# A change to a kernel

A Trainium2 kernel in raw Bass. Each change is traced through the code before it is run; then its result is given, and at the end why.

## The inputs

From the reference program:

~~~python
D_MODEL = 2048
BATCH = 1
SEQ = 256
DEPTH = 1
CHUNK = 64
EPS = 1e-6
S5_GROUPS = 32
S5_GROUP_DIM = 16
S5_WIDTH = S5_GROUPS * S5_GROUP_DIM
S5_STATE = 64
S5_DT_MIN = 1e-3
S5_DT_MAX = 1e-1
HG_HEADS = 6
HG_DK = 128
HG_DV = 128
HG_KEY_WIDTH = HG_HEADS * HG_DK
HG_WIDTH = HG_HEADS * HG_DV
ML_HEADS = 4
ML_DH = 192
ML_WIDTH = ML_HEADS * ML_DH
ML_CONV = 4
MIX_WIDTH = S5_WIDTH + HG_WIDTH + ML_WIDTH
N_BRANCH = 3
FFN_DIM = 5632
FFN_CONV = 3
IN_WIDTHS = (S5_WIDTH,
             HG_KEY_WIDTH, HG_KEY_WIDTH,
             HG_WIDTH, HG_WIDTH,
             ML_WIDTH, ML_WIDTH, ML_WIDTH,
             ML_HEADS, ML_HEADS,
             N_BRANCH * D_MODEL)
IN_TOTAL = 12040
_first_inputs = first_inputs
_narrow_inputs = first_inputs
MLA_HEADS = 8
Q_LORA = 512
KV_LORA = 512
QK_NOPE = 128
QK_ROPE = 64
V_DIM = 128
ROPE_THETA = 10000.0
Q_BLOCK = 128
DIL_HEADS = 8
DIL_DIM = 128
DIL_PATTERNS = ((128, 1), (512, 4), (2048, 16))
DIL_BLOCK = 64
N_BRANCH_2 = 2
def setup_inputs(seed=0):
    out = dict(first_inputs(seed))
    for name, value in second_inputs(seed + 1).items():
        if name != "x":
            out[name + "_2"] = value
    return out
def setup_inputs(seed=0):
    import zlib
    import numpy as np
    out = dict(_drawn_inputs(seed))
    spreads = {}
    factors = {'g_mix_2': 8.0,
     'b_gate_2': 8.0,
     'g_cq_2': 8.0,
     'w_uq_2': 8.0,
     'g_ckv_2': 8.0,
     'w_ukv_2': 6.286,
     'g_q_nope_2': 8.0,
     'g_q_rope_2': 8.0,
     'g_k_nope_2': 8.0,
     'g_k_rope_2': 8.0,
     'g_q_dil_2': 64.0,
     'g_k_dil_2': 64.0,
     'w_o_mla_2': 6.285,
     'g_ffn_2': 29.765}
    for name, (base, spread) in spreads.items():
        noise = np.random.default_rng([zlib.crc32(name.encode()), seed]).standard_normal(out[name].shape)
        drawn = base * np.exp(spread * noise) if base else spread * noise
        out[name] = __import__('jax').numpy.asarray(drawn.astype(out[name].dtype))
    for name, factor in factors.items():
        out[name] = (out[name] * factor).astype(out[name].dtype)
    return out
~~~

## The kernel

This version passes the check below. Parts that the changes do not touch are left out, as marked.

~~~python
from contextlib import ExitStack
import numpy as np
import concourse.bass as bass
from concourse import mybir
F32 = mybir.dt.float32
R32 = mybir.dt.float32r
I32 = mybir.dt.int32
ALU = mybir.AluOpType
ACT = mybir.ActivationFunctionType
AX = mybir.AxisListType
P = 128
T = 256
# ... lines 13 to 25 left out
ML = 4
# ... lines 27 to 55 left out
for _h in range(ML):
# ... lines 57 to 84 left out
        before, free = self.consumed[s].value(), self.drained[s].value()
# ... lines 86 to 88 left out
            self.lowered[s].add()
        if drained:
            self.drained[s].add()
        return s, self.landed[s].value(), before, self.consumed[s].value(), free
    def enter(self, i, turns=1, drained=1, split=0):
        self.turns = turns
        for counts, per in ((self.landed, 16), (self.rounded, split), (self.lowered, split),
                            (self.consumed, 1), (self.drained, drained)):
            for c in counts:
                c.enter(i, per * turns)
    def leave(self, n):
        self.pos += (n - 1) * self.turns * RING
        for c in self.landed + self.rounded + self.lowered + self.consumed + self.drained:
            c.leave(n)
    def skip(self, n, drained=True, split=False):
        for _ in range(n):
            self.next(drained, split)
    def token_flags(self, odd):
        return [(q < 2) == odd for q in range(RING)]
    def token_banks(self, odd):
        return [(self.pos + q) % RING for q, kept in enumerate(self.token_flags(odd)) if kept]
    def skip_tokens(self, groups):
        for g in range(groups):
            for kept in self.token_flags(g % 2 == 1):
                self.next(kept, True)
    def all_drained(self):
        return [(c.sem, c.value()) for c in self.drained]
def build(nc, t, out):
    with ExitStack() as ctx:
        def sb(name, shape, dt=F32):
            return ctx.enter_context(nc.sbuf_tensor(name, shape, dt))
        def alias(name, base, shape, at=0, more=0):
            return nc.alloc_sbuf_tensor_at(name, shape, R32, offset=base + at * T * 4 + more)
        ring = sb("ring", [P, RING, UNIT])
        ring_base = nc.sbuf_base - RING * UNIT * 4
        xT = sb("xT", [P, KT, T])
        hT = sb("hT", [P, KT, T])
        hT_base = nc.sbuf_base - KT * T * 4
        vec = sb("vec", [P, VCOLS])
        cst = sb("cst", [P, 3, P])
        pick = sb("pick", [P, 3, 2 * HEADS - 1])
        w_if = sb("w_if", [P, KT, 32 + ML])
        ones = sb("ones", [P, P])
        acol = sb("acol", [P, TB, ML])
        lb = sb("lb", [P, 4, HG])
        s5c = sb("s5c", [P, 16, S5_STATES])
        s5p = sb("s5p", [P, S5_STEPS, 2, S5_STATES])
        small = sb("small", [P, 2, 8])
        xms = sb("xms", [P, T])
        xrs = sb("xrs", [P, T])
        xtmp = sb("xtmp", [P, T])
        sb("arena_pad", [P, -nc.sbuf_base % 128 // 4])
        ARENA = nc.sbuf_bytes_remaining // 4 // 16 * 16
        arena = sb("arena", [P, ARENA])
        arena_base = nc.sbuf_base - ARENA * 4
        def tiles(at, n):
            assert at + n * T <= ARENA, (at + n * T, ARENA)
            return arena[:, at:at + n * T].rearrange("p (k t) -> p k t", t=T)
        w_low = alias("w_low", ring_base, [P, RING, UNIT])
        w_high = alias("w_high", arena_base, [P, RING, UNIT], 94, W_SHIFT)
        mix_high, mix_low = (alias(f"mix_{n}", arena_base, [P, KT, T], a) for n, a in (("high", 46), ("low", 62)))
        in2_early = alias("in2_early", hT_base, [P, 8, 2, T])
        in2_mid = alias("in2_mid", arena_base, [P, 3, 2, T], 88)
        in2_next = alias("in2_next", arena_base, [P, 1, 2, T], 127)
        in2_late = alias("in2_late", arena_base, [P, KT - LATE, 2, T], 44)
        in2 = [part[:, k] for part, n in ((in2_early, 8), (in2_mid, 3), (in2_next, 1), (in2_late, KT - LATE))
               for k in range(n)]
        in2_high, in2_low = [x[:, 0] for x in in2], [x[:, 1] for x in in2]
        out_both = alias("out_both", arena_base, [P, 2, KT + 2, T], 28)
        out2_both = alias("out2_both", arena_base, [P, 2, KT, T], 18)
        out_high, out_low, out2_high, out2_low = out_both[:, 0], out_both[:, 1], out2_both[:, 0], out2_both[:, 1]
        y_high, y_low = alias("y_high", arena_base, [P, 12, T], 4), alias("y_low", arena_base, [P, M_TILES, T], 0)
        u_high = alias("u_high", hT_base, [P, S5_TILES, T])
        y2_high, y2_low = alias("y2_high", arena_base, [P, KT, T], 66), alias("y2_low", arena_base, [P, 26, T], 0)
        up_early, up_late = alias("up_early", hT_base, [P, 8, 2, T]), alias("up_late", arena_base, [P, 8, 2, T], 78)
        ups = [part[:, k] for part in (up_early, up_late) for k in range(8)]
        acts_both = alias("acts_both", arena_base, [P, 2, FF_TILES, T], 0)
        acts_low, acts_high = acts_both[:, 0], acts_both[:, 1]
        MT = tiles(0, M_TILES)
        VN = arena[:, 34 * T:46 * T].rearrange("p (b h c) -> p b h c", b=TB, c=P)
# ... lines 169 to 175 stand in the diff
        HK, HPR, HX1 = tiles(W, 6), tiles(W + 6 * T, 6), tiles(W + 12 * T, 6)
        HX0, HF, HQ = MT[:, CX0:CX0 + 6], MT[:, F0:F0 + 6], MT[:, Q0:Q0 + 6]
        PD = tiles(W + 18 * T, 6)
        PO = arena[:, W + 24 * T:W + 27 * T].rearrange("p (h c) -> p h c", h=HG)
        hmask = arena[:, W + 33 * T:W + 37 * T].bitcast(I32).rearrange("p (l c) -> p l c", l=8)
        HO, HSQ = HX1, HX0
        SR = tiles(W, S5_STATES)
        SI = tiles(OG0 * T, S5_STATES)
        turn_c, turn_s = tiles(W + 16 * T, 4), tiles(W + 20 * T, 4)
        tmp_r, tmp_i = tiles(W + 24 * T, 4), tiles(W + 28 * T, 4)
        GA = tiles(W + 33 * T, 4)
        powers = arena[:, 90 * T:94 * T].rearrange("p (j n a) -> p j n a", j=4, a=S5_SIDE)
        ACTS = tiles(0, FF_TILES)
        cv = tiles(127 * T, 4)
        sum2, square2 = arena[:, 129 * T:130 * T], arena[:, 130 * T:131 * T]
        final_rs, mix2_rs = arena[:, 52 * T:53 * T], arena[:, 53 * T:54 * T]
        P2 = tiles(0, 26)
        VD = arena[:, 26 * T:34 * T].rearrange("p (b h c) -> p b h c", b=TB, c=P)
        G2 = tiles(34 * T, 32)
        QN, QR, KN = tiles(66 * T, 8), tiles(74 * T, 4), tiles(78 * T, 8)
        VM = arena[:, 86 * T:94 * T].rearrange("p (b h c) -> p b h c", b=TB, c=P)
        LSQ, LMS, LRS = tiles(78 * T, 4), tiles(82 * T, 1), tiles(83 * T, 1)
        SQ, MS, RS = tiles(94 * T, 8), tiles(102 * T, 8), tiles(110 * T, 8)
        band = tiles(118 * T, 6)
        CQ, CKV, KR = P2[:, 0:4], P2[:, 4:8], P2[:, 8:10]
        QD, KD = P2[:, 10:18], P2[:, 18:26]
        OA = P2[:, 0:8]
        ES = [SQ[:, 0:2], SQ[:, 2:4]]
        PS = [SQ[:, 4:6], SQ[:, 6:8]]
        BS = [RS[:, 0:2], RS[:, 2:4]]
        bank = [ctx.enter_context(nc.psum_tensor(f"bank{i}", [P, 2, T], F32)) for i in range(8)]
        bank_row = [b[:].rearrange("p a t -> p (a t)") for b in bank]
        def sem(name):
            return ctx.enter_context(nc.semaphore(name))
        landed = [sem(f"unit_landed{s}") for s in range(RING)]
        rounded = [sem(f"unit_rounded{s}") for s in range(RING)]
        lowered = [sem(f"unit_lowered{s}") for s in range(RING)]
        consumed = [sem(f"unit_consumed{s}") for s in range(RING)]
        drained = [sem(f"bank_drained{s}") for s in range(RING)]
        x_landed = [sem(f"x_landed{g}") for g in range(4)]
        gain_landed, vec_landed, cst_landed = sem("mix_norm_landed"), sem("vec_landed"), sem("cst_landed")
        start_rounded, start_lowered = sem("start_rounded"), sem("start_lowered")
        start_squared, start_summed = sem("start_squared"), sem("start_squares_summed")
        factor_turned, mix_done, h_normed = sem("token_factor_turned"), sem("mix_function_done"), sem("h_normalised")
        hmask_landed, band_landed, x_stored = sem("hmask_landed"), sem("band_landed"), sem("x_stored")
        ones_set = sem("ones_set")
        dve_chain, act_chain = sem("dve_chain"), sem("act_chain")
        norm_squared, norm_summed = sem("norm_squared"), sem("norm_summed")
        norm_mean, norm_rooted, norm_done = sem("norm_mean"), sem("norm_rooted"), sem("norm_done")
        norm_rows, norm_spread = sem("norm_rows_ready"), sem("norm_rows_spread")
        conv_ready, conv_act, qk_ready = sem("ml_conv_ready"), sem("ml_conv_act"), sem("ml_qk_ready")
        if_summed, rows_abs, rows_log, rows_ready, rows_thr = (sem("ml_if_summed"), sem("ml_rows_abs"),
                                                               sem("ml_rows_log"), sem("ml_rows_ready"),
                                                               sem("ml_rows_threshold"))
        cast_done, cast_taken = sem("ml_broadcast_done"), sem("ml_broadcast_taken")
        ml_scored, ml_arg, ml_exp, ml_p = sem("ml_scored"), sem("ml_arg"), sem("ml_exp"), sem("ml_p")
        ml_den_taken = sem("ml_den_taken")
        ml_den, ml_rden, ml_num, ml_h = sem("ml_den"), sem("ml_rden"), sem("ml_num"), sem("ml_h")
        ml_done = sem("ml_done")
        hg_x, hg_scored, hg_taken, hg_out, hg_kept = (sem("hg_x"), sem("hg_scored"), sem("hg_taken"),
                                                      sem("hg_out"), sem("hg_kept"))
        hg_done = sem("hg_done")
        lb_arg, lb_exp = sem("hg_bound_arg"), sem("hg_bound_exp")
        s5_arg, s5_fn = sem("s5_arg"), sem("s5_function")
        s5_fed, s5_in, s5_states = sem("s5_fed"), sem("s5_input_kept"), sem("s5_states")
        s5_scaled, s5_tabled = sem("s5_input_scaled"), sem("s5_turns_made")
        s5_pre, s5_gelu = sem("s5_pre"), sem("s5_gelu")
        s5_gate, s5_done = sem("s5_gate"), sem("s5_done")
        silu_pair, ff_done, conv_made = sem("silu_pair"), sem("ff_act_done"), sem("ff_conv_made")
        half_copied = sem("ff_low_half_copied")
        x_normed, gains_made = sem("x_normalised"), sem("mix2_gains_made")
        raw_squared2, raw_summed2 = sem("raw_squared_with_gain"), sem("raw_squares_with_gain_summed")
        merged_rounded, merged_lowered = sem("merged_rounded"), sem("merged_lowered")
        y_rounded, y_lowered = sem("y_rounded"), sem("y_lowered")
        y2_rounded, y2_lowered = sem("y2_rounded"), sem("y2_lowered")
        raw_rounded, raw_lowered = sem("raw_rounded"), sem("raw_lowered")
        raw_squared, raw_summed = sem("raw_squared"), sem("raw_squares_summed")
        acts_rounded, acts_lowered = sem("acts_rounded"), sem("acts_lowered")
        last_acts_lowered = sem("last_acts_lowered")
        down_drained = [sem(f"down_drained{b}") for b in range(2)]
        at_scored, at_max, at_exp, at_p = sem("at_scored"), sem("at_max"), sem("at_exp"), sem("at_p")
        at_turned, at_pt, at_out, at_kept = sem("at_turned"), sem("at_pt"), sem("at_out"), sem("at_kept")
        at_bias, at_sum = sem("at_bias"), sem("at_biased")
        block = ctx.enter_context(nc.Block())
        def v(name, n=0, rows_=P):
            c = VAT[name] + n
            return vec[0:rows_, c:c + 1]
        def all_tiles(sq, n):
            return [[(ones[:], sq[:, k]) for k in range(n)]]
        def picked(h, part=0):
            return pick[:, part, HEADS - 1 - h:2 * HEADS - 1 - h]
# ... lines 267 to 274 stand in the diff
            X_NORM,
            dict(src=HH, sq=MSQ, rows=ML, n=ML_DH, groups=[
                [(picked(h, 1 + a // 64 if b - a < P else 0), MSQ[:, k]) for k, a, b, _ in PIECES[h]]
                for h in range(ML)]),
            dict(src=HO, sq=HSQ, rows=HG, groups=each_tile(HSQ, HG), n=P),
            X_NORM,
            X_NORM,
            X_NORM,
            dict(src=CQ, sq=LSQ, ms=LMS, rs=LRS, groups=all_tiles(LSQ, 4), n=512),
            dict(src=CKV, sq=LSQ, ms=LMS, rs=LRS, groups=all_tiles(LSQ, 4), n=512),
            dict(src=KR, sq=SQ[:, 0:2], ms=MS[:, 0:1], rs=RS[:, 0:1], n=64,
                 groups=[[(blk32, SQ[:, 0]), (blk32, SQ[:, 1])]]),
            dict(src=QD, sq=SQ, rows=HEADS, groups=each_tile(SQ, HEADS), n=P),
            dict(src=KD, sq=SQ, rows=HEADS, groups=each_tile(SQ, HEADS), n=P),
            dict(src=QN, sq=SQ, rows=HEADS, groups=each_tile(SQ, HEADS), n=P),
            dict(src=QR, sq=SQ[:, 0:4], ms=MS[:, 0:2], rs=RS[:, 0:2], n=64,
                 groups=[[(blk32, SQ[:, g]), (blk32, SQ[:, 2 + g])] for g in range(2)]),
            dict(src=KN, sq=SQ, rows=HEADS, groups=each_tile(SQ, HEADS), n=P),
            X_NORM,
        ]
        @block.sync
        def _(sp):
            units = Units(landed, rounded, lowered, consumed, drained)
            gains = VAT["mix_norm"] + KT
            def load_x(g):
                sp.dma_start(xT[:, 4 * g:4 * g + 4], t["xT"][:, 4 * g:4 * g + 4]).then_inc(x_landed[g], 16)
            def load(src, cols=UNIT):
                s, _, before, _, _ = units.next(False)
                if not isinstance(before, int) or before > 0:
                    sp.wait_ge(consumed[s], before)
                sp.dma_start(ring[:, s, 0:cols], src).then_inc(landed[s], 16)
            def stream(src, rounds, cols=UNIT):
                with sp.Fori(0, rounds) as i:
                    units.enter(i, drained=0)
                    for j in range(RING):
                        load(src[i * RING + j], cols)
                units.leave(rounds)
            w = t["w_mix"]
            sp.dma_start(vec[:, 0:gains], t["vec"][:, 0:gains]).then_inc(gain_landed, 16)
            load_x(0)
            load(w[0])
            for g in range(1, 4):
                load_x(g)
            load(w[1])
            sp.dma_start(vec[:, gains:], t["vec"][:, gains:]).then_inc(vec_landed, 16)
            for j in range(2, RING):
                load(w[j])
            sp.dma_start(cst[:], t["cst"]).then_inc(cst_landed, 16)
            sp.dma_start(pick[:], t["pick"]).then_inc(cst_landed, 16)
            sp.dma_start(w_if[:], t["w_if"]).then_inc(cst_landed, 16)
            sp.dma_start(hmask, t["hmask"]).then_inc(hmask_landed, 16)
            for j in range(RING, 10):
                load(w[j])
            stream(w[10:46], 9)
            load(t["w_qk"][0], 8 * ML_DH)
            load(t["w_gates"][0])
            load(t["w_qk"][1], 8 * ML_DH)
            for j in range(1, 4):
                load(t["w_gates"][j])
            stream(t["w_gates"][4:24], 5)
            for half in range(2):
                load(t["s5_b"][half], S5_TILES * P)
                load(t["w_gates"][24 + 2 * half])
                load(t["w_gates"][25 + 2 * half])
            stream(t["w_gates"][28:44], 4)
            for j in (44, 45):
                load(t["w_gates"][j])
            load(t["s5_c"], 2 * S5_STATES * S5_ROWS)
            load(t["w_gates"][46])
            load(t["w_glu"][0])
            load(t["w_gates"][47])
            stream(t["w_branch"], 4)
            stream(t["w_out"], 4)
            stream(t["w_up"], 22)
            stream(t["w_down"], 16, DOWN * P)
            stream(t["w_in2"][0:24], 6)
            for j in (24, 25):
                load(t["w_in2"][j])
            stream(t["w_in2"][26:34], 2)
            for j in range(3):
# ... lines 355 to 371 left out
        def _(pe):
# ... lines 373 to 377 left out
            def mm(o, lhsT, rhs, first=True, last=True):
                return nc.tensor.matmul(o, lhsT, rhs, start=first, stop=last)
# ... lines 380 to 421 left out
                        last = mm(bank[s][:, 0], w_low[:, s, c], pairs[k][:, 0], False, k == KT - 1)
                    return last
                return body
            def project_split(high, low, waits=None, at=0):
                def body(s):
                    for k in range(KT):
                        if waits:
                            waits(k)
                        last = mm3(bank[at + s][:, 0], s, k, high[k], low[k], k == 0, k == KT - 1)
                    return last
                return body
            merges = [0]
            def merged_out(both):
                n = merges[0]
                merges[0] += 1
                def waits(k):
                    pe.wait_ge(merged_lowered, KT * n + k + 1)
                pairs = [both[:, :, k] for k in range(KT)]
                unit_split(project_pairs(pairs, waits))
                for j in range(3):
                    unit_split(project_pairs(pairs))
                rounds_split(3, project_pairs(pairs))
            def project(s):
                for k in range(KT):
                    last = mm(bank[s][:, 0], ring[:, s, k * P:(k + 1) * P], hT[:, k], k == 0, k == KT - 1)
                return last
            def tokens(odd, high, low):
                banks = units.token_banks(odd)
                for s in banks:
                    pe.wait_ge(drained[s], units.drained[s].value())
                for q, kept in enumerate(units.token_flags(odd)):
                    s, _, _, _, _ = units.next(kept, True)
                    pe.wait_ge(lowered[s], units.lowered[s].value())
                    for b in range(TB):
                        o, tok = bank_row[banks[b]], slice(b * P, (b + 1) * P)
                        for j in range(4):
                            k, c = 4 * q + j, slice(512 * j, 512 * (j + 1))
                            mm(o, high[k][:, tok], w_high[:, s, c], k == 0, False)
                            mm(o, high[k][:, tok], w_low[:, s, c], False, False)
                            last = mm(o, low[k][:, tok], w_high[:, s, c], False, k == KT - 1)
                    last.then_inc(consumed[s], 1)
            def drained_all():
                for s, n in units.all_drained():
                    pe.wait_ge(s, n)
            raws = [0]
            def raw_unit(project, second=False):
                n = raws[0]
                raws[0] += 1
                def waits(k):
                    pe.wait_ge(raw_lowered, KT * n + k + 1)
                unit_split(project(waits))
                pe.wait_ge(raw_summed, (KT - 1) * raws[0])
                if second:
                    for b in range(2):
                        pe.wait_ge(down_drained[b], 1 + KT // 2)
                mm(bank[4][:, 0], ones[:], xms[:]).then_inc(norm_summed, 1)
                norm[0] += 1
                if second:
                    pe.wait_ge(raw_summed2, KT - 1)
                    mm(bank[5][:, 0], ones[:], sum2).then_inc(norm_summed, 1)
                    norm[0] += 1
            other_sums = [0]
            def sum_squares():
                n = NORMS[norm[0]]
                norm[0] += 1
                other_sums[0] += 1
                pe.wait_ge(norm_squared, other_sums[0])
                if "rows" in n:
                    parts = [x for parts in n["groups"] for x in parts]
                    for k, (one, sq) in enumerate(parts):
                        last = mm(bank[4][0:HEADS, 0], one, sq, k == 0, k == len(parts) - 1)
                    last.then_inc(norm_summed, 1)
                    return
                for g, parts in enumerate(n["groups"]):
                    for k, (one, sq) in enumerate(parts):
                        last = mm(bank[4 + g // 2][:, g % 2], one, sq, k == 0, k == len(parts) - 1)
                last.then_inc(norm_summed, 1)
            casts = [0]
            def spread_rows():
                rows_ = NORMS[norm[0] - 1]["rows"]
# ... lines 502 to 508 stand in the diff
            def banks_back():
                pe.wait_ge(norm_mean, norm[0])
            def turn_factor():
                for b in range(TB):
                    c = slice(b * ML, (b + 1) * ML)
                    last = mm(bank[RING + 1][:, 1, c], xrs[0:ML, b * P:(b + 1) * P], ident[0:ML, 0:ML])
                last.then_inc(factor_turned, 1)
            def down(m):
                pe.wait_ge(acts_lowered, SPLIT_UP * (m + 1))
                with pe.Fori(0, 8) as i:
                    units.enter(i, turns=2, drained=0, split=1)
                    for c in down_free:
                        c.enter(i, 1)
                    for b in range(2):
                        pe.wait_ge(down_drained[b], down_free[b].value())
                        down_free[b].add()
                        for q in range(4):
                            s, _, _, _, _ = units.next(False, split=True)
                            pe.wait_ge(lowered[s], units.lowered[s].value())
                            for k in range(DOWN):
                                n = q * DOWN + k
                                if n == SPLIT_UP:
                                    pe.wait_ge(last_acts_lowered, 2 * m + 1)
                                if n == FF_TILES - 2:
                                    pe.wait_ge(last_acts_lowered, 2 * m + 2)
                                c = slice(k * P, (k + 1) * P)
                                mm(bank[4 + b][:], w_high[:, s, c], acts_both[:, :, n], n == 0, False)
                                last = mm(bank[4 + b][:, 1], w_low[:, s, c], acts_high[:, n], False, n == FF_TILES - 1)
                            last.then_inc(consumed[s], 1)
                units.leave(8)
                for c in down_free:
                    c.leave(8)
            mix_highs, mix_lows = each(mix_high), each(mix_low)
            unit_split(project_split(mix_highs, mix_lows, lambda k: pe.wait_ge(start_lowered, k + 1), at=RING))
            for j in range(1, RING):
                unit_split(project_split(mix_highs, mix_lows, at=RING))
                if j == 2:
                    norm[0] += 1
                    pe.wait_ge(ones_set, 1)
                    pe.wait_ge(start_summed, 1)
                    for k in range(4):
                        last = mm(bank[RING][:, 1], ones[:], hT[:, k], k == 0, k == 3)
                    last.then_inc(norm_summed, 1)
            for j in range(RING):
                unit_split(project_split(mix_highs, mix_lows), bank_used=False)
            unit_split(project_split(mix_highs, mix_lows))
            pe.wait_ge(cst_landed, 48)
            pe.wait_ge(norm_done, 1)
            turn_factor()
            unit_split(project_split(mix_highs, mix_lows))
            for g in range(3):
                tokens(g % 2 == 1, mix_highs, mix_lows)
            rounds_split(6, project_split(mix_highs, mix_lows))
            pe.wait_ge(h_normed, KT)
            for k in range(KT):
                last = mm(bank[7][0:32 + ML, 0], w_if[:, k], hT[:, k], k == 0, k == KT - 1)
            last.then_inc(if_summed, 1)
            pe.wait_ge(conv_act, 1)
            for part in range(2):
                s = take()
                if part:
                    pe.wait_ge(qk_ready, 1)
                for h in range(ML):
                    for o, q0, q1, e in PIECES[h]:
                        for n, (k, _, _, _) in enumerate(PIECES[h]):
                            c = (2 * h + n) * ML_DH + e
                            last = mm(bank[4 + o // 2][q0:q1, o % 2], ring[:, s, c:c + q1 - q0], CA[:, k],
                                      n == 0, n == 1)
                last.then_inc(consumed[s], 1)
                unit(project)
            unit(project)
            pe.wait_ge(rows_ready, 1)
            pe.wait_ge(qk_ready, 2)
# ... lines 582 to 594 stand in the diff
            for h in range(ML):
                for b in range(TB):
                    for n, (k, p0, p1, _) in enumerate(PIECES[h]):
                        last = mm(bank[4 + h][:, b, b * P:T], KH[p0:p1, k, b * P:(b + 1) * P],
                                  QH[p0:p1, k, b * P:T], n == 0, n == 1)
                last.then_inc(ml_scored, 1)
            unit(project)
            unit(project)
            pe.wait_ge(ml_p, ML)
            for h in range(ML):
                mm(bank[4 + h // 2][:, h % 2], ones[:], PM[:, h, 0:T], True, False)
                last = mm(bank[4 + h // 2][:, h % 2, P:T], ones[:], PM[:, h, T:T + P], False, True)
            last.then_inc(ml_den, 1)
            unit(project)
            pe.wait_ge(ml_den_taken, 1)
            vals = VN[:, :, 6:12].rearrange("p b h c -> p b (h c)")
            for h in range(ML):
                for k, p0, p1, e in PIECES[h]:
                    c = h * ML_DH + e
                    mm(bank[4 + k // 2][p0:p1, k % 2], vals[:, 0, c:c + p1 - p0], PM[:, h, 0:T], True, False)
                    last = mm(bank[4 + k // 2][p0:p1, k % 2, P:T], vals[:, 1, c:c + p1 - p0],
                              PM[:, h, T:T + P], False, True)
            last.then_inc(ml_num, 1)
            unit(project)
            sum_squares()
            unit(project)
            spread_rows()
            unit(project)
            unit(project)
            rows_back()
            for lvl in range(9):
                pe.wait_ge(hg_x, lvl + 1)
                if lvl:
                    pe.wait_ge(hg_taken, lvl)
                X = [HX0, HX1][lvl % 2]
                for h in range(HG):
                    if lvl == 8:
                        last = mm(bank_row[4 + h // 4][:, h % 4 * P:(h % 4 + 1) * P], X[:, h, 0:P], X[:, h, P:T])
                    else:
                        for b in range(TB):
                            c = slice(b * P, (b + 1) * P)
                            last = mm(bank[4 + h // 2][:, h % 2, c], (X if lvl else HK)[:, h, c],
                                      (X if lvl else HQ)[:, h, c])
                last.then_inc(hg_scored, 1)
                if lvl < 8:
                    unit(project)
            pe.wait_ge(hg_taken, 9)
            for h in range(HG):
                mm(bank[4 + h // 2][:, h % 2, 0:P], VN[:, 0, h], PD[:, h, 0:P])
                mm(bank[4 + h // 2][:, h % 2, P:T], VN[:, 0, h], PO[:, h], True, False)
                last = mm(bank[4 + h // 2][:, h % 2, P:T], VN[:, 1, h], PD[:, h, P:T], False, True)
            last.then_inc(hg_out, 1)
            unit(project)
            unit(project)
            sum_squares()
            unit(project)
            spread_rows()
            unit(project)
            rows_back()
            pe.wait_ge(norm_done, 3)
            for f in range(S5_TILES):
                if f % 2 == 0:
                    s = take()
                for part in range(2):
                    c = (2 * part + f % 2) * P
                    for n in range(4):
                        r = slice(S5_ROWS * n, S5_ROWS * (n + 1))
                        if f and part == 0:
                            pe.wait_ge(s5_in, 4 * (f - 1) + n + 1)
                        last = mm(bank[4 + n][:, part], ring[r, s, c:c + P], MT[r, U0 + f])
                        if part:
                            last.then_inc(consumed[s] if f % 2 and n == 3 else s5_fed, 1)
                unit(project)
            rounds(4, project)
            unit(project)
            unit(project)
            s = take()
            for f in range(S5_TILES):
                pe.wait_ge(s5_states, f + 1)
                for part, st in enumerate((SR, SI)):
# ... lines 675 to 783 left out
            for h in range(2 * HEADS):
# ... lines 785 to 793 left out
                for b in range(TB):
                    for c in range(TB):
                        last = nc.tensor.transpose(bank[6][:, c, b * P:(b + 1) * P],
                                                   ES[h % 2][:, b, c * P:(c + 1) * P], ident)
# ... lines 798 to 819 left out
        def _(act):
# ... lines 821 to 924 left out
            def root():
                n = NORMS[norm[0] - 1]
                act.wait_ge(norm_mean, norm[0])
                if "rows" in n:
                    m, r = xms[0:n["rows"]], xrs[0:n["rows"]]
                else:
                    m, r = ((n[k][:] if n[k] in (xms, xrs) else n[k]) for k in ("ms", "rs"))
# ... lines 932 to 967 left out
            link(A(acol[:], bank[RING + 1][:, 1, 0:TB * ML].rearrange("p (b h) -> p b h", h=ML), ACT.Copy))
# ... lines 969 to 1000 left out
            link(A(rows[:, 0], rows[:, 0], ACT.Exp, scale=-1.0))
            A(rows[:, 0], rows[:, 0], ACT.Ln, bias=1.0).then_inc(rows_log, 1)
            for n, (dst, scale) in enumerate(((QH, 1.0), (KH, ML_DH ** -0.5))):
# ... lines 1004 to 1008 left out
                if n:
                    act.wait_ge(rows_ready, 1)
                    A(rows[:, 5], rows[:, 4], ACT.Exp, scale=-1.0).then_inc(rows_thr, 1)
# ... lines 1012 to 1014 left out
            A(acol[:], bank[4][:, 0, 0:TB * ML].rearrange("p (b h) -> p b h", h=ML), ACT.Copy)
# ... lines 1016 to 1023 left out
            for h in range(ML):
# ... lines 1025 to 1142 left out
            link(A(acol[:], bank[RING + 1][:, 1, 0:TB * ML].rearrange("p (b h) -> p b h", h=ML), ACT.Copy))
# ... lines 1144 to 1218 left out
        def _(dve):
# ... lines 1220 to 1261 left out
            def row_factors():
# ... lines 1263 to 1266 left out
                ms, rs, tmp = xms[0:n["rows"]], xrs[0:n["rows"]], xtmp[0:n["rows"]]
                V.tensor_scalar(ms, bank[4][0:n["rows"], 0], 1.0 / n["n"], EPS, M, ADD).then_inc(norm_mean, 1)
# ... lines 1269 to 1303 left out
            refine(xms[:], xrs[:], xtmp[:])
            V.tensor_copy(xtmp[:, 0:1], xrs[:, 0:1]).then_inc(norm_done, 1)
# ... lines 1306 to 1354 left out
            def s5_table(j, k):
# ... lines 1356 to 1362 left out
                cw, sw = (s5p[:, 4 * j + k, c].rearrange("p (n o) -> p n o", o=1)
                          .broadcast_to([P, S5_STATES, d]) for c in range(2))
# ... lines 1365 to 1394 left out
            def empty(u):
# ... lines 1396 to 1398 left out
                tt(MT[:, n], bank[s + RING if u < RING else s][:, 0], xrs[:]).then_inc(drained[s], 1)
            MIX = 46
            for u in range(MIX):
# ... lines 1402 to 1425 left out
                if u >= MIX - KT:
                    k = u - (MIX - KT)
                    stt(hT[:, k], xT[:, k], v("mix_norm", k), xrs[:]).then_inc(h_normed, 1)
# ... lines 1429 to 1431 left out
            link(V.tensor_scalar(rows[:, 2], bank[7][0:ML, 0], v("b_ig", 0, ML), None, ADD))
            link(V.tensor_scalar(rows[:, 3], bank[7][32:32 + ML, 0], v("b_fg", 0, ML), None, ADD))
            stt(rows[:, 0], rows[:, 3], -1.0, rows[:, 3], M, MAX).then_inc(rows_abs, 1)
            link(V.tensor_scalar(rows[:, 3], rows[:, 3], 0.0, None, MIN))
            dve.wait_ge(rows_log, 1)
            link(tt(rows[:, 3], rows[:, 3], rows[:, 0], SUB))
            link(V.memset(rows[:, 4], 1.0))
            link(V.tensor_tensor_scan(rows[:, 1], rows[:, 4], rows[:, 3], 0.0, M, ADD))
            link(tt(rows[:, 2], rows[:, 2], rows[:, 1], SUB))
            link(V.tensor_tensor_scan(rows[:, 3], rows[:, 2], rows[:, 2], 0.0, MAX, MAX))
            tt(rows[:, 4], rows[:, 1], rows[:, 3], ADD).then_inc(rows_ready, 1)
# ... lines 1443 to 1448 left out
            for h in range(ML):
# ... lines 1450 to 1452 left out
            for h in range(ML):
# ... lines 1454 to 1473 left out
            for h in range(ML):
# ... lines 1475 to 1483 left out
            for h in range(ML):
# ... lines 1485 to 1495 left out
            def meet(lvl):
# ... lines 1497 to 1503 left out
                if B < P:
                    n = [P, HG * T // (2 * B), B]
                    link(tt(pr[:, :, 0], pr[:, :, 0], pf[:, :, 1, B - 1:B].broadcast_to(n)))
                    link(tt(pf[:, :, 1], pf[:, :, 1], pf[:, :, 0, B - 1:B].broadcast_to(n)))
            meet(1)
            meet(2)
            for lvl in range(9):
# ... lines 1511 to 1514 left out
                else:
                    m = hmask[:, lvl:lvl + 1].broadcast_to([P, 4, P])
# ... lines 1517 to 1540 left out
            with dve.Fori(0, S5_TILES) as i:
# ... lines 1542 to 1544 left out
                lo_c, lo_s = (powers[:, j, four].rearrange("p n (o a) -> p n o a", o=1).broadcast_to(size)
                              for j in (0, 1))
                hi_c, hi_s = (powers[:, j, four].rearrange("p n (a o) -> p n a o", o=1).broadcast_to(size)
# ... lines 1548 to 1563 left out
                for n in range(4):
                    m = mag[:, bass.ds(i * 4 + n, 1)].broadcast_to([P, T])
# ... lines 1566 to 1715 left out
            def convolved(n, half, o, s):
# ... lines 1717 to 1723 left out
                link(tt(x, x, xrs[:]))
# ... lines 1725 to 1735 left out
            def scaled(n, half, o, s):
# ... lines 1737 to 1740 left out
                made_half(tt(o, o, xrs[:]), half)
# ... lines 1742 to 1787 left out
            refine(xms[:], xrs[:], xtmp[:], to=final_rs)
# ... lines 1789 to 1796 left out
            refine(xms[:], xrs[:], xtmp[:], to=mix2_rs)
            link(tt(xrs[:], final_rs, mix2_rs))
            V.tensor_copy(xtmp[:, 0:1], xrs[:, 0:1]).then_inc(norm_done, 1)
            dve.wait_ge(norm_done, norm[0])
            IN2 = 26
            for u in range(IN2):
# ... lines 1803 to 1806 left out
                tt(P2[:, u], bank[s][:, 0], xrs[:])
                tt(xtmp[:], bank[s][:, 1], xrs[:]).then_inc(drained[s], 1)
# ... lines 1809 to 1827 left out
            def rope(x1, x2, n):
                c, s = cos.broadcast_to([P, n, T]), sin.broadcast_to([P, n, T])
# ... lines 1830 to 1950 left out
def host_layout(g):
# ... lines 1952 to 1960 left out
    qk = np.zeros((2, P, ML, 2, ML_DH), np.float32)
    for h in range(ML):
# ... lines 1963 to 1998 left out
    def put(name, cols, rows=P):
        vec[0:rows, VAT[name]:VAT[name] + cols.shape[1]] = cols
# ... lines 2001 to 2024 left out
    put("b_ig", g["ml_b_ig"][0].reshape(ML, 1), ML)
    put("b_fg", g["ml_b_fg"][0].reshape(ML, 1), ML)
# ... lines 2027 to 2059 left out
~~~

## The check

Each version is built for the chip and then run in the instruction-level simulator with its race detector on. The run must end, and the outputs must be finite and agree with the reference within bounds. A version can fail by a data race, a semaphore race, a deadlock, NaN or inf, wrong values, a read of memory that it has not written, or a refusal by the build. The simulator fills memory that was never written with NaN and refuses most reads of bytes that still belong to an earlier tile.

## Change 1, to the kernel above

~~~diff
--- before.py
+++ after.py
@@ -169,7 +169,8 @@
         G = tiles(46 * T, 48)
         W = 94 * T
         CA, QH, KH = tiles(78 * T, 6), tiles(W + 6 * T, 6), tiles(W + 12 * T, 6)
-        rows = arena[0:ML, W + 18 * T:W + 24 * T].rearrange("p (k t) -> p k t", t=T)
+        row_tiles = tiles(W + 18 * T, 6)
+        rows = row_tiles[0:ML]
         MB, TH = tiles(W + 24 * T, 4), tiles(W + 28 * T, 4)
         PM = arena[:, 78 * T:84 * T].rearrange("p (h c) -> p h c", h=ML)
         HH, MSQ = CA, QH
@@ -267,8 +268,8 @@
         def each_tile(sq, n):
             return [[(picked(k), sq[:, k])] for k in range(n)]
         blk32, ident, causal = cst[:, 0], cst[:, 1], cst[:, 2]
-        def spread(h, n):
-            return ident[0:n, h:h + 1].broadcast_to([n, P])
+        def spread(h):
+            return ident[:, h:h + 1].broadcast_to([P, P])
         squares = [xrs, xtmp]
         X_NORM = dict(src=xT, ms=xms, rs=xrs, groups=[None], n=D)
         NORMS = [
@@ -502,7 +503,7 @@
                 casts[0] += 1
                 pe.wait_ge(norm_rows, casts[0])
                 for h in range(rows_):
-                    last = mm(bank[4 + h // 2][:, h % 2], spread(h, rows_), xrs[0:rows_])
+                    last = mm(bank[4 + h // 2][:, h % 2], spread(h), xrs[:])
                 last.then_inc(norm_spread, 1)
             def rows_back():
                 pe.wait_ge(norm_done, norm[0])
@@ -582,13 +583,13 @@
             for b in range(TB):
                 mm(bank[4][:, 0, b * ML:(b + 1) * ML], rows[:, 2, b * P:(b + 1) * P], ident[0:ML, 0:ML])
             for h in range(ML):
-                last = mm(bank[5 + h // 2][:, h % 2], spread(h, ML), rows[:, 3])
+                last = mm(bank[5 + h // 2][:, h % 2], spread(h), row_tiles[:, 3])
             last.then_inc(cast_done, 1)
             unit(project)
             pe.wait_ge(rows_thr, 1)
             pe.wait_ge(cast_taken, 1)
             for h in range(ML):
-                last = mm(bank[5 + h // 2][:, h % 2], spread(h, ML), rows[:, 5])
+                last = mm(bank[5 + h // 2][:, h % 2], spread(h), row_tiles[:, 5])
             last.then_inc(cast_done, 1)
             unit(project)
             pe.wait_ge(cast_taken, 2)
~~~

### Trace

1. The hunks in order.
   - Hunk 1: `row_tiles = tiles(W + 18 * T, 6)` is a [128, 6, 256] view, and `rows = row_tiles[0:ML]` is its first 4 partitions.
   - Hunk 2: `spread(h)` returns column h of `ident` over 128 partitions, broadcast to [128, 128]. It was n rows.
   - Hunk 3: `spread_rows` reads `xrs[:]` (128 partitions) into `bank[4 + h // 2][:, h % 2]`. It was `xrs[0:rows_]`.
   - Hunk 4: the two `cast_done` loops read `row_tiles[:, 3]` and `row_tiles[:, 5]` in full, into banks 5 and 6.
   - No wait, increment or PSUM destination changes.

2. Is `rows` the same memory? The old form was `arena[0:ML, W + 18 * T:W + 24 * T]` rearranged with t=T. The new one takes columns 112T to 118T on all partitions through `tiles`, then partitions 0 to 3. Shape is [4, 6, 256] both ways. The assert in `tiles` asks 118T <= ARENA, and `cv = tiles(127 * T, 4)` already asks for 131T. The DVE and ACT writes to `rows[:, 0]` through `rows[:, 5]` hit the same bytes as before.

3. Is the arithmetic the same? For head h, the stationary operand is `ident[:, h:h+1]` repeated over 128 columns: partition p holds 1 if p = h, otherwise 0. A matmul computes lhsT.T @ rhs, so each output row is the sum over p of ident[p, h] * rhs[p, t], which is rhs[h, t] plus 124 zero products for ML (122 for HG, 120 for HEADS). For h = 0, 1, 2 and 3 the one stands in a partition that the row code writes. The result is exact if every other partition is finite, because 0 times NaN or inf is NaN. What stands in partitions 4 to 127 is therefore the question.

4. Size and legality. The stationary operand is [128, 128], the moving one [128, 256], both F32 in SBUF from partition 0. The output is [128, 256] in half a bank: 1 KiB of the 2 KiB. The zero-step broadcast in the free dimension existed already; only the contraction grew from 4, 6 or 8 to 128. Each matmul still opens and closes its own half with `first=True, last=True`. The second half's start clears written-bits, not data, as the Trainium skill's PSUM page states, and nothing accumulates later on the first half.

5. Who wrote partitions 4 to 127 of tiles 115 and 117 before the cast? `rows` writes cover only partitions 0 to 3. The neighbours are QH at 100 to 106, KH at 106 to 112, MB at 118 to 122 and TH at 122 to 126; none covers 115 or 117. PM and CA stand at 78 to 84. Taken alone, these would leave the bytes unwritten, and the simulator would supply NaN.

6. That list is incomplete: `w_high = alias("w_high", arena_base, [P, RING, UNIT], 94, W_SHIFT)` starts at tile 94. In `tokens`, k = 4 * q + j with j up to 3 reaches KT = 16 over RING slots, so RING = 4, and c runs to 512 * 4, so UNIT = 2048. The view holds 4 * 2048 = 8192 words, which is 32 tiles: 94 to 126 plus the shift. `hmask` lies from W + 33T = 127T and is loaded during the mix stream, while `w_high` is in use, so a working kernel keeps the shift within 1024 bytes. Slot 2 then covers 110T to 118T, moved by at most one tile. Tiles 115 and 117 are inside the view on all 128 partitions.

7. Were those slots filled before the cast? The mix phase uses split units: `project_split` over all RING slots many times, three `tokens` groups reading `w_high[:, s, c]` for all j, then `rounds_split(6, ...)`. Each unit uses the full 2048 columns over 128 partitions, so every column of slots 1 to 3 has been written with rounded weights, which are finite. The gate units use `unit(project)`, which reads `ring` and `hT` and so leaves `w_high` alone. The stale values are old finite weights, multiplied by 0.

8. Does a different name make the read refused? These are raw SBUF bytes at fixed offsets, not pool tiles, and the kernel overlays `arena` views and aliases throughout. The bytes have been written, and no slot is released or reassigned.

9. Is the PE read ordered after the `w_high` writes? PE itself consumes those weights; the printed `tokens` has `pe.wait_ge(lowered[s], ...)` before the matmuls. The body of the split-unit helper is left out, but its matmuls read the same `w_high` bytes, so its wait has to cover them. The casts come later on PE after that, and also after `pe.wait_ge(rows_ready, 1)` or `rows_thr`.

10. Is a later writer newly in conflict? The next users of tiles 115 and 117 are PD (tiles 112 to 118) and SR, both over all partitions. Such a write also hits partitions 0 to 3 of the same columns, which PE read before the change, so the order that protected the old read protects the new one. The write `rows[:, 5]` by ACT can run beside cast 1 but is on tile 117, while cast 1 reads tile 115; cast 2 waits on `rows_thr`.

11. `xrs[:]` in `spread_rows`: is it written on every partition? The first X_NORM runs `refine(xms[:], xrs[:], xtmp[:])`, then `V.tensor_copy(xtmp[:, 0:1], xrs[:, 0:1]).then_inc(norm_done, 1)`, and PE has `pe.wait_ge(norm_done, 1)` before `turn_factor`. The ML and HG row norms write 4 and 6 partitions, and the rest keep finite inverse roots.

12. In the second half, `link(tt(xrs[:], final_rs, mix2_rs))` fills all partitions before the in2 evacuations `tt(P2[:, u], bank[s][:, 0], xrs[:])`, whose `drained` increments PE meets before reusing banks. The QD, KD, QN and KN norms then overwrite 8 partitions. The rest stay finite and ordered. Full writes afterwards (`squares = [xrs, xtmp]`) overlap partitions 0 to 7, which were already guarded against this read.

13. Callers: the printed uses of `spread` are the three that the diff alters, each with one argument.

14. Weighing. The riskiest access is `row_tiles[:, 3]` on partitions 4 to 127, which only the `w_high` alias fills; the line that closes it is `w_high = alias("w_high", arena_base, [P, RING, UNIT], 94, W_SHIFT)`, with the mix phase's reads of it on PE. The `xrs[:]` read is closed by the full-width `refine`. What is left is the unseen W_SHIFT and helper bodies. The forecast is that this version passes, with unchanged values.

Verdict before the run: it passes the check (chance of passing: 84 in 100).

### Result

The version read memory that it had not written, or went out of bounds.

~~~text
RuntimeError: Attempt to read data for sbuf tensor arena (id: 23) accessed memory that's potentially conflicting with
  - w_high_50 (line 121, 
~~~

## Trying a fix

The message refuses a read through `arena` because its bytes conflict with `w_high_50`, allocated at line 121; the text is cut after that. `w_high` overlays arena from tile 94 and, from its size, spans slots that cover tiles 115 and 117. The mix phase fills them through the alias. `rows` writes then reclaim only partitions 0 to 3, while hunk 4 makes the casts read `row_tiles[:, 3]` and `row_tiles[:, 5]` on 128. Partitions 4 to 127 still belong to `w_high`, so step 8 was wrong, and zero factors do not excuse a read. A repair that keeps the reads on 128 partitions can write both tiles on all partitions through `arena`, after the last use of the weights and before the row values. The point after the first read of `bank[7]` supplies that order. `xrs` has full-width writes under its own name.

~~~diff
--- before.py
+++ after.py
@@ -1432,4 +1432,5 @@
             dve.wait_ge(if_summed, 1)
             link(V.tensor_scalar(rows[:, 2], bank[7][0:ML, 0], v("b_ig", 0, ML), None, ADD))
+            link(V.memset(row_tiles[:, 3:6], 0.0))
             link(V.tensor_scalar(rows[:, 3], bank[7][32:32 + ML, 0], v("b_fg", 0, ML), None, ADD))
             stt(rows[:, 0], rows[:, 3], -1.0, rows[:, 3], M, MAX).then_inc(rows_abs, 1)
~~~

The memset gives tiles 115 to 117 to `arena` with finite zeros. It follows the read of `bank[7]`, which needs `if_summed` and so every earlier matmul on `w_high`; `link` orders it before the row writes, and `rows_ready` carries it to ACT and PE. The tiles hold no live row yet. The remaining risks are the left-out body of `link`, another user of these tiles, and a hidden fault in the full `xrs` reads. These look small. Chance of passing: 86 in 100.

The patched version passed the check.

The run confirms that one full-width write through `arena` before the row values lets both casts keep 128 partitions; it was not run on a chip. The memset cures the fault and keeps every hunk, at the price of one more DVE write in the row chain. Tile 116 need not be cleared, since no cast reads it wide. The patch prints `dve.wait_ge(if_summed, 1)` before the memset; that the memset ends before the row writes rests on `link`, whose body is left out.

## Why change 1 failed

The deciding rule is the check's own: it refuses a read of bytes that still belong to an earlier tile, and `alloc_sbuf_tensor_at` makes each overlay a tensor of its own, however the offsets coincide. Before the change each row cast read 4 partitions, which the row code had written through `arena` itself.

On a chip (not run) the stale bytes look to be finite weights multiplied by identity zeros, which add nothing, so probably only the checker objects. The split-unit code that fills `w_high` is left out; a NaN or inf pattern there would spoil every output row.

The trace in hindsight. Step 8 failed. It asked whether a different name makes the read refused and answered "These are raw SBUF bytes at fixed offsets, not pool tiles", assuming ownership is tracked only for pool tiles. Steps 5 and 6 had already found that no `arena` write they list covers the added partitions and that the alias does. Asking under which name those bytes were last written gives the result.

Step 14 made the same alias "the line that closes it"; it is the cause. Step 3's 124, 122 and 120 count only the added zero products: each output now has 127 in all. Step 10 names SR as a later user of tiles 115 and 117, but 32 groups of 64 states fill 16 tiles, so SR ends at tile 110; `turn_s`, at 114 to 118, is a view that covers them. Steps 11 and 12 on `xrs[:]` agree with the patched version, which keeps that read.

To carry over. When a change widens a read to bytes that its own view never wrote, find the last writer of the added bytes and the tensor name it used; under this checker, finite leftovers of an overlaid tensor are refused even when multiplied by zero.
